# A change to a kernel

A Trainium2 kernel in Tile. Each change is traced through the code before it is run; then its result is given, and at the end why.

## The inputs

From the reference program:

~~~python
D_MODEL = 1024
BATCH = 1
SEQ = 1024
DEPTH = 1
DEC_BATCH = 1
DEC_SEQ = 64
PAST_LEN = 512
CHUNK = 64
D_MIX = D_MODEL
D_SSM = D_MIX // 2
D_POOL = D_MIX - D_SSM
SSM_HEAD_DIM = 64
SSM_HEADS = D_SSM // SSM_HEAD_DIM
SSM_GROUPS = 2
SSM_HPG = SSM_HEADS // SSM_GROUPS
D_STATE = 128
CONV_W = 4
CONV_DIM = D_SSM + 2 * SSM_GROUPS * D_STATE
SSD_BLOCK = CHUNK
POOL_WINDOWS = (2, 4, 8, 16)
N_POOL_GROUPS = len(POOL_WINDOWS)
POOL_GROUP = D_POOL // N_POOL_GROUPS
POOL_HIST = max(POOL_WINDOWS) - 1
D_FF = ((8 * D_MODEL + 2) // 3 + 255) // 256 * 256
D_PLE = 256
IN_COLS = D_SSM + CONV_DIM + SSM_HEADS + D_POOL
EPS = 1e-6
kernel_name = "ssd_pool_hybrid_stream_step"
~~~

The reference program's inputs, by name, type and shape:

~~~text
x_prompt: float32 [1, 1024, 1024]
x_sample: float32 [1, 64, 1024]
state_ssm: float32 [1, 1, 8, 64, 128]
state_conv: float32 [1, 1, 3, 1024]
state_pool: float32 [1, 1, 15, 512]
p_prompt: float32 [1, 1, 1024, 256]
p_sample: float32 [1, 1, 64, 256]
pre_mix_g: float32 [1, 1024]
w_in: float32 [1, 1024, 2056]
conv_w: float32 [1, 4, 1024]
conv_b: float32 [1, 1024]
dt_bias: float32 [1, 8]
a_log: float32 [1, 8]
d_skip: float32 [1, 8]
ssm_norm_g: float32 [1, 512]
pool_w: float32 [1, 4, 128, 128]
pool_b: float32 [1, 4, 128]
pool_scale: float32 [1, 512]
w_out: float32 [1, 1024, 1024]
post_mix_g: float32 [1, 1024]
pre_ffn_g: float32 [1, 1024]
w_gate: float32 [1, 1024, 2816]
w_up: float32 [1, 1024, 2816]
w_down: float32 [1, 2816, 1024]
post_ffn_g: float32 [1, 1024]
w_ple_gate: float32 [1, 1024, 1024]
w_ple_proj: float32 [1, 256, 1024]
ple_norm_g: float32 [1, 1024]
~~~

## The kernel

This version passes the check below. Parts that the changes do not touch are left out, as marked.

~~~python
from contextlib import ExitStack
import concourse.bass as bass
import concourse.tile as tile
from concourse import mybir
from concourse._compat import with_exitstack
F32 = mybir.dt.float32
F32R = mybir.dt.float32r
I32 = mybir.dt.int32
AF = mybir.ActivationFunctionType
ALU = mybir.AluOpType
PSUM = bass.MemoryType.PSUM
P = 128
SEQ = 1024
DEC = 64
T = SEQ + DEC
CH = ((0, 272), (272, 272), (544, 272), (816, 272))
CW = 272
NC = len(CH)
LAST = NC - 1
ORD_X = (0, 1, 2, 3)
ORD_Z = (0, 1, 2, 3)
ORD_F = (0, 1, 2, 3)
ORD_E = (0, 1, 2, 3)
NB_SSD = (3, 5, 7, 9)
POL = (3, 2, 1, 0)
SEQ_IN = '4567pppp'
NZ = 3
XM, XF, XP = 'GGGD', 'GDGD', 'GDDD'
XE = ('AD', 'AD', 'AD', 'AD')
# ... lines 30 to 35 stand in the diff
P_W = 2
P_SSD = 0
P_GATE = 3
P_MIX = 2
P_XP = 3
P_CONV = 3
P_SQ = 1
P_SQM = 0
P_XS = 3
P_SQH = 0
P_DT = 3
P_DTE = 1
# ... lines 48 to 54 stand in the diff
X_LATE = 18
NK = 8
EPS = 1e-6
HIST = 15
CONVW = SEQ + 3 + DEC
EXTW = HIST + SEQ + HIST + DEC
NFF = 22
NSSD = 9
_PCOLS = {}
# ... lines 64 to 76 left out
def chunk_parts(c):
    t0, n = CH[c]
    if c < LAST:
        return ((0, n, 0, t0),)
    return ((0, n - DEC, 0, t0), (n - DEC, DEC, 1, 0))
class Sem:
    def __init__(self, n):
        self.free = n
    def ok(self):
        return self.free > 0
    def take(self):
        assert self.free > 0
        self.free -= 1
    def give(self):
        self.free += 1
class Banks:
    def __init__(self):
        self.order = list(range(8))
        self.pairs = False
        self.held = {}
    @property
    def free(self):
        return len(self.order)
    def ok(self):
        return bool(self.order)
    def ok2(self):
        return any(b ^ 1 in self.order for b in self.order)
    def take(self):
        b = self.order[0]
        if self.pairs:
            b = next((x for x in self.order if x ^ 1 not in self.order), b)
        self.order.remove(b)
        return b
    def take2(self):
        b = min((b for b in (0, 2, 4, 6) if b in self.order and b + 1 in self.order),
                key=lambda b: max(self.order.index(b), self.order.index(b + 1)))
# ... lines 113 to 116 left out
        self.held[id(ap)] = ap, bs
        return ap
    def give(self, ap):
        self.order.extend(self.held.pop(id(ap))[1])
class Slots:
    def __init__(self):
        self.small, self.page, self.held = [], [], {}
    def free(self, page=False):
        return len(self.page) + (0 if page else len(self.small))
    def take(self, name, dtype, page=False):
        q = self.page if page or not self.small else self.small
        slot = q.pop(0)
        pool, tag, width = slot
        t = pool.tile([P, width], dtype, tag=tag, name=name)
        if width > 4 * CW:
            t = t[:, :4 * CW]
        self.held[id(t)] = t, q, slot
        return t
    def give(self, t):
        _, q, slot = self.held.pop(id(t))
        q.append(slot)
class Act:
    def __init__(self, slots, name):
        self.slots = slots
        self.raw = [[slots.take(f"{name}_{s}{h}", F32R, True) for h in range(2)] for s in range(2)]
        self.pages = [[t.rearrange("p (k t) -> p k t", k=4) for t in ts] for ts in self.raw]
    def v(self, s, k, n=None):
        return self.pages[s][k // 4][:, k % 4, :n]
    def give(self):
        for ts in self.raw:
            for t in ts:
                self.slots.give(t)
class Wt:
    def __init__(self, hi, lo, give=None):
        self.t = hi, lo
        self.give = give
    def v(self, s, k):
        return self.t[s][:, k, :]
class At(float):
    pass
class Layout:
    PIECE = 0.92
    def __init__(self):
        self.now = T0
        self.seq = 0
        self.jobs = []
        self.busy = {"A": BA, "D": BD, "G": 0.0}
        self.port = {"E": 0.0, "G": 0.0}
        self.done = 0.0
        self.mem = 0.0
        self.rate = RATE
        self.fill = []
        self.filling = False
    def spawn(self, gen, prio=5):
        self.seq += 1
        job = {"gen": gen, "prio": (prio, self.seq), "t": max(self.now, self.done), "eng": "P", "req": None, "ready": 0.0}
        if self.step(job):
            self.jobs.append(job)
            self.jobs.sort(key=lambda j: j["prio"])
    def step(self, job):
# ... lines 177 to 184 left out
        if not callable(req):
            wait = req[2] if len(req) > 2 else 0
            eng = "D" if req[0] == "E" else req[0]
            job["ready"] = max(job["t"] + (HOP if eng != job["eng"] else HOPS), wait) if isinstance(wait, At) else job["t"] + (0.04 if wait == TW else wait * self.PIECE if wait >= 3 else HOP if eng != job["eng"] else HOPS)
# ... lines 189 to 192 left out
    def tick(self, length=None):
        self.now += (length or self.PIECE / 2)
        far = self.now + AHEAD
        while True:
# ... lines 197 to 231 left out
            start, job = best
# ... lines 233 to 241 left out
    def until(self, cond, what=""):
        n = 0
        while not cond():
            if self.fill and not self.filling and self.fill[0][0]():
                self.filler()
                continue
            self.tick()
            n += 1
            assert n < 500, what
# ... lines 251 to 254 left out
    def drain(self):
        self.until(lambda: not self.jobs, "drain")
@with_exitstack
def trunk(ctx, tc, xT, par, wmix, wdt, poolw, wout, wff, wdn, wpg, wpp, pT, ssm0,
          yT, ssm_o, conv_o, pool_o, h1_d, pool_d, e_d, af_d, ac_d):
    nc = tc.nc
    ve, ac, gp, pe, sy = nc.vector, nc.scalar, nc.gpsimd, nc.tensor, nc.sync
# ... lines 262 to 264 left out
    actp = ctx.enter_context(tc.tile_pool(name="actp", bufs=1))
    slots = Slots()
# ... lines 267 to 275 left out
    lay = Layout()
    spawn, tick, until = lay.spawn, lay.tick, lay.until
    banks = Banks()
# ... lines 279 to 289 left out
    def bankn(q, name):
        if q.n == 2:
            return bank2(name)
        until(banks.ok, name)
        b = banks.take()
        return banks.hold(psall[:, b:b + 1, :CW], b)
# ... lines 296 to 300 left out
    def dma(dst, src, cols):
        sy.dma_start(dst, src)
        return lay.load(cols)
    def dma_add(dst, src, cols):
        gp.dma_start(dst, src, accum_op=ALU.add)
# ... lines 306 to 317 left out
    def sub(eng, lo, src, hi):
        eng.tensor_tensor(lo, src, hi.bitcast(F32), ALU.subtract)
    wsem = Sem(2)
    W = {}
# ... lines 322 to 327 left out
    def wjob(name, src, tag, bufs, ready=None, width=2 * NK * P, raw=None, at=None, free=None, start=None, keep=lambda: 0):
        k = tag_n[tag] = tag_n.get(tag, -1) + 1
        tag_done.setdefault(tag, 0)
        def gen():
# ... lines 332 to 334 left out
            if raw is None:
                yield lambda: wsem.ok() and slots.free() > keep()
                wsem.take()
                rt, raw = small(f"raw_{name}")
                yield ("S", 0, 0)
                at = dma(raw, src, NK * P)
                def free():
                    slots.give(rt)
                    wsem.give()
# ... lines 344 to 372 left out
    def mmt(n):
        return (1.0625 * n + 12) / 2400
    PASSES = ((0, 0), (0, 1), (1, 0))
# ... lines 376 to 382 left out
    def mm3(w, act, L, ks=range(NK)):
        return [(w.v(wi, k), act.v(xi, k, L)) for wi, xi in PASSES for k in ks]
    def run_k(pairs, act, L, have, what):
        left, first = list(range(NK)), True
        while left:
# ... lines 388 to 393 left out
            first = False
            tick(3 * len(pairs) * mmt(L))
    def rstd_job(accs, L, D, name, got, fast=False, rest=None, free=nts.give):
# ... lines 397 to 445 left out
    class Halves:
        def __init__(self, pages):
            self.left, self.halves, self.of, self.stay = pages, [], {}, True
        def ok(self):
            return bool(self.halves) or self.left > 0 and slots.free(True) > 0
        def take(self, name):
            if not self.halves:
                t = slots.take(name, F32, True)
                self.left -= 1
                two = [t[:, 2 * CW * h:2 * CW * h + 2 * CW].rearrange("p (c t) -> p c t", c=2) for h in range(2)]
                for v in two:
                    self.of[id(v)] = t, two
                self.halves.extend(two)
            return self.halves.pop(0)
        def give(self, v):
            self.halves.append(v)
            if not self.stay:
                self.drop()
# ... lines 464 to 471 left out
    n2 = Halves(NN2)
    class SumSq:
        def __init__(self, name, n, then, prio):
            self.name, self.n, self.then, self.prio = name, n, then, prio
            self.acc, self.begun, self.done = None, False, 0
        def add(self, src, used=None):
            spawn(self.job(src, used), self.prio)
        def job(self, src, used):
            first, self.begun = not self.begun, True
            yield lambda: (first or self.acc is not None) and n2.ok()
            sq = n2.take(f"sq_{self.name}")
            yield ("A", 0.65, 1)
            ac.activation(sq, src, AF.Square)
            if used:
                used()
            if first:
                self.acc = sq
            else:
                yield ("E", 0.72)
                ve.tensor_tensor(self.acc, self.acc, sq, ALU.add)
                n2.give(sq)
            self.count()
# ... lines 494 to 503 left out
        def free(self):
            n2.give(self.acc)
    pha = ExitStack()
    keep = pha.enter_context(tc.tile_pool(name="keep", bufs=1, reuse_waits="tile"))
    extp = ctx.enter_context(tc.tile_pool(name="extp", bufs=1, side="right", reuse_waits="tile"))
    class Exts:
        def __init__(self, n):
            self.order, self.held = [f"ext{i}" for i in range(n)], {}
        def ok(self):
            return bool(self.order)
        def give(self, t):
            self.order.append(self.held.pop(id(t))[1])
# ... lines 516 to 521 left out
    erp = early.enter_context(tc.tile_pool(name="erp", bufs=6, side="right", reuse_waits="tile"))
# ... lines 523 to 535 left out
        exts.held[id(t)] = t, tag
# ... lines 537 to 540 left out
    xsem = Sem(6)
# ... lines 542 to 544 left out
    def x_dma(c, k2):
        L = CH[c][1]
        xsem.take()
        raw = erp.tile([P, 2, CW], F32, tag="xr", name=f"xraw{c}_{k2}")
# ... lines 549 to 562 left out
    def dt_evac(ps, c):
        t0, L = CH[c]
# ... lines 565 to 580 left out
        for _, _, used in pair:
# ... lines 582 to 588 left out
        ac.activation(X[c].v(0, k, L), rv, AF.Identity, scale=pcol("pre_mix_g", k))
# ... lines 590 to 612 left out
            (ve if add_e == "D" else gp).tensor_tensor(x_acc[c][:, :L], x_acc[c][:, :L], sq[:, :L], ALU.add)
# ... lines 614 to 618 left out
    def x_rstd(c, acc, fast=False):
        t0, L = CH[c]
# ... lines 621 to 633 left out
    for _ in range(NWARM):
# ... lines 635 to 650 left out
    early_raw[1] = (raw1, dma(raw1, wmix[1], NK * P), lambda: (slots.give(rt1), wsem.give()))
# ... lines 652 to 660 left out
    for i in [1, 2, 3] + MID + [12, 13, 14, 15]:
        r, at, free = early_raw.get(i, (None, None, None))
# ... lines 663 to 691 left out
    def x_job():
        for k2 in range(2):
            x_spawn(ORD_X[1], k2, *xr1[k2], P_XP)
        for c in ORD_X[1:]:
            for k2 in range(2 if c == ORD_X[1] else 0, 4):
                yield xsem.ok
# ... lines 698 to 700 left out
    def proj_evac(ps, c, dst, off_prompt, off_sample, after=None, pre=None):
# ... lines 702 to 725 left out
    def conv_post(i):
        pre = PRE[i]
        dst = xs[:, i] if i < 4 else (bt[:, i - 4] if i < 6 else ct[:, i - 6])
        yield ("A", 1.25, 1)
        ac.activation(dst, pre[:, 0:CONVW], AF.Identity, bias=pcol("conv_b", i), scale=pcol("conv_w", i))
        for w_ in range(1, 4):
# ... lines 732 to 767 left out
    NH = 8 * NSSD
    def ct_(name):
        return keep.tile([P, NH], F32, name=name)
# ... lines 771 to 773 left out
    def pw_job():
        for g in range(2):
            src = pwr[g][:, :2 * P].rearrange("p (g d) -> p g d", g=2)
# ... lines 777 to 783 left out
    def dt_chain():
# ... lines 785 to 794 left out
        s1, s2, s3, s1w = s1w[:, :NH], s2[:, :NH], s3[:, :NH], s1w[:, NH:NH + P]
# ... lines 796 to 807 left out
        ac.activation(s1, s1, AF.Exp, scale=-1.0)
# ... lines 809 to 832 left out
        ve.scalar_tensor_tensor(dta.rearrange(by_c, h=8), dt.rearrange(by_c, h=8), -1.0,
                                ea[:, :8].unsqueeze(1).broadcast_to([P, NSSD, 8]), ALU.mult, ALU.mult)
        for _ in range(2):
# ... lines 836 to 848 left out
        at = dma(ac_d, s1w[:NH], 1)
# ... lines 850 to 864 left out
    def decay(c):
# ... lines 866 to 868 left out
        at = dma(e, ac_d[8 * c:8 * c + 8].partition_broadcast(P), 2 * P)
# ... lines 870 to 876 left out
    def ssd(c):
        sample, first = c == 8, c == 0
        L = DEC if sample else P
        t0 = SEQ + 3 if sample else P * c
# ... lines 881 to 1032 left out
        for c, (t0, L) in enumerate(CH):
# ... lines 1034 to 1082 left out
    zsem = Sem(NZ)
    def z_job(i, c, ps, zz):
        t0, L = CH[c]
        yield zsem.ok
# ... lines 1087 to 1094 left out
        for s, n, v in parts_view(i, c):
            yield ("E", 0.12 + n * 0.00125, 1)
            ve.tensor_tensor(v, v, z[:, s:s + n], ALU.mult)
        zsem.give()
        zz.append(i)
    def gate(c, zz):
        t0, L = CH[c]
        accs = []
        for g in range(2):
# ... lines 1104 to 1110 left out
            yield ("E", 0.45)
            ve.tensor_tensor(acc[:, :L], acc[:, :L], sq[:, :L], ALU.add)
            nts.give()
            accs.append(acc)
        got = []
        yield from rstd_job(accs, L, 256.0, f"g_{c}", got, fast=True, free=lambda: (nts.give(), nts.give()))
        yield lambda: M[c] is not None
# ... lines 1118 to 1125 left out
    def mix_split(c, i):
        for s, n, v in parts_view(i, c):
            yield ("A", 0.12 + n * 0.0012, 1)
            ac.copy(M[c].v(0, i)[:, s:s + n], v)
        for s, n, v in parts_view(i, c):
            yield ("E", 0.12 + n * 0.00125)
            sub(ve, M[c].v(1, i)[:, s:s + n], v, M[c].v(0, i)[:, s:s + n])
        mix_done[c, i] = 1
    def pool_mix(c, i):
        L = CH[c][1]
        yield lambda: ((c, i) in spilled or i in pool_n) and nts.ok()
# ... lines 1137 to 1139 left out
        yield ("S", 0, 3)
        yield from pool_split(c, i, p_, dma(p_[:, :L], pool_d[c][:, i], L))
    def pool_split(c, i, p_, wait=1):
        L = CH[c][1]
        yield ("A", 0.4, wait)
        ac.copy(M[c].v(0, 4 + i, L), p_[:, :L])
        yield ("G", 0.91)
        sub(gp, M[c].v(1, 4 + i, L), p_[:, :L], M[c].v(0, 4 + i, L))
        nts.give()
        mix_done[c, 4 + i] = 1
    for m in range(NK):
        spawn(wjob(f"out_{m}", wout[m], "w" if m < 3 else "pg", 3, start=(lambda: bool(opened)) if m > 4 else None), 3)
    for c in ORD_Z:
# ... lines 1153 to 1162 left out
        M[c] = Act(slots, f"mix{c}")
        for i in range(4):
            spawn(pool_mix(c, i), 2 if c == ORD_Z[0] else 4)
        spawn(gate(c, zz), P_GATE)
    NP = NFF // 2
    FORMS = ("B11", "B21", "T2", "T1", "T3", "T4", "B22")
    MW = {1: ("A11", "B11"), 2: ("A12", "B21"), 3: ("S4", "B22"), 4: ("A22", "T4"),
          5: ("S1", "T1"), 6: ("S2", "T2"), 7: ("S3", "T3")}
# ... lines 1171 to 1178 stand in the diff
        L = CH[c][1]
        flag = []
        used = [0]
        scaled = [0, 0]
        ss2 = SumSq(f"h{c}", 4, lambda: spawn(second(), 0), P_SQH)
        def two(i):
            if XM[i] != "A":
                yield n2.ok
                xr = n2.take(f"xr{c}_{i}")
                yield ("S", 0, 0)
                at = dma(xr, xT[c][:, 2 * i:2 * i + 2], 2 * L)
# ... lines 1190 to 1196 left out
            if XM[i] == "A":
                yield ("S", 0, 0)
                yield ("S", 0, dma_add(v, xT[c][:, 2 * i:2 * i + 2], 2 * L))
            elif XM[i] == "G":
                yield ("G", 1.35, at)
                gp.tensor_tensor(v, v, xr, ALU.add)
            else:
                yield ("E", 0.73, at)
                ve.tensor_tensor(v, v, xr, ALU.add)
            if XM[i] != "A":
                n2.give(xr)
            at = dma(h1_d[c][:, 2 * i:2 * i + 2], v, 2 * L)
            ss2.add(v, lambda: spawn(scale(i, v, at), P_SCL))
        def scale(i, v, at):
            for q in range(2):
                yield ("A", 0.48, at)
# ... lines 1213 to 1232 left out
    def hforms(p):
        raw = {(kh, th): mfp[2 * p + th][kh] for kh in range(2) for th in range(2)}
        b = {key: tiles4(t) for key, t in raw.items()}
        lo = set()
        def form(f, src):
            yield lambda: slots.free(True) >= 2
            ts = [slots.take(f"h{p}_{f}_{s}", F32R, True) for s in range(2)]
            h_need[0] -= 2
            vs = [tiles4(t) for t in ts]
            yield ("A", 1.0, 1)
            ac.copy(vs[0], src)
            def low():
                yield ("E", 1.29)
                sub(ve, vs[1], src, vs[0])
                lo.add(f)
                HF[p][f] = vs, ts
            spawn(low(), 0)
        def add(dst, x, y):
            yield ("E", 1.29)
            ve.tensor_tensor(dst, x, y, ALU.subtract)
        yield lambda: (2 * p, 0) in normed
        yield from form("B11", b[0, 0])
        yield lambda: (2 * p, 1) in normed
        yield from form("B21", b[1, 0])
        yield lambda: (2 * p + 1, 0) in normed and "B11" in lo
        yield from add(b[0, 0], b[0, 1], b[0, 0])
        yield from form("T1", b[0, 0])
        yield lambda: (2 * p + 1, 1) in normed and "T1" in lo
        yield from add(b[0, 0], b[1, 1], b[0, 0])
# ... lines 1262 to 1276 stand in the diff
            ac.activation(mf[:, i % 2 * 2 + q, :], d[:, q, :], AF.Identity, scale=pcol("post_mix_g", 2 * i + q))
        ss.add(d, lambda: banks.give(d))
    class Unit:
        def __init__(self, name, ks, srcs, ready, b, used, keep=False):
# ... lines 1281 to 1287 stand in the diff
            yield lambda: ((not n or late) and rsem.free >= 2
                           and not (n and units[n - 1].keep and not u.keep and len(all_forms) < 7 * n)
                           and slots.free() >= 2 + (h_need[0] if n and not slots.small else 0))
            rsem.take()
            rsem.take()
            ts = [slots.take(f"raw_{u.name}_{h}", F32) for h in range(2)]
            yield ("S", 0, 0)
            vs, at = [], None
            for t, (src, shape) in zip(ts, u.srcs):
                v = t[:, :2 * u.ks * P]
                at = dma(v.rearrange("p (a b n) -> p a b n", b=shape[1], n=P) if len(shape) > 1 else
                         v.rearrange("p (a n) -> p a n", n=P), src, 2 * u.ks * P)
                if len(shape) > 1:
                    v = v.rearrange("p (k h n) -> p h k n", h=2, n=P)
                else:
                    v = v.rearrange("p (h k n) -> p h k n", h=2, n=P)
                vs.append(v)
            u.at = at
            u.a = {"A11": vs[0][:, 0], "A12": vs[0][:, 1], "A21": vs[1][:, 0], "A22": vs[1][:, 1]}
# ... lines 1307 to 1318 stand in the diff
                u.room = [(t, t[:, w * i:w * i + w], left) for i in range(n)]
            t, v, left = u.room.pop(0)
            v = v.rearrange("p (s k n) -> p s k n", s=2, n=P)
            yield ("A", 0.1 + 0.13 * u.ks, u.at)
            ac.copy(v[:, 0], src)
            def give():
# ... lines 1325 to 1347 stand in the diff
        prev = None
        for u in units:
            yield lambda: u.r is not None
# ... lines 1351 to 1357 stand in the diff
            yield from add(u, "A21", "A11", "A21", ALU.subtract)
# ... lines 1359 to 1366 stand in the diff
    class Pass:
        def __init__(self, u, on, ps=(0, 1), last=True, **kw):
            self.u, self.on, self.ps, self.last = u, on, ps, last
# ... lines 1370 to 1375 stand in the diff
        wf, bf = MW[m]
        until(lambda: wf in u.wf, f"{u.name} {wf}")
        until(lambda: all(u.ready(bf, p) for p in q.ps), f"{u.name} {bf}")
        w = u.wf[wf]
        for k in range(u.ks):
            for wi, xi in PASSES:
                for p in q.ps:
                    pe.matmul(d[:, p - q.ps[0], :], w.v(wi, k), u.b(bf, xi, p, k), start=start and not k and not wi and not xi,
                              stop=k == u.ks - 1 and wi == 1, skip_group_check=True)
            tick(3 * q.n * mmt(CW))
        if q.last:
            u.wf.pop(wf).give()
        for p in q.ps:
            u.used(bf, p)
        q.on(q, m)
    A_DONE = {}
    def evac(q, m):
        tA, tD = (0.65, 0.73) if q.n == 2 else (0.42, 0.45)
        sl, pl, gate = q.sl, q.pl, q.gate is None
        def finish(blk, t):
            if gate:
# ... lines 1397 to 1399 left out
                ac.activation(t[:, sl], t[:, sl], AF.Silu)
                q.a[blk] = t
            else:
                yield lambda: blk in q.gate.a
                g = q.gate.a[blk]
                yield ("E", tD)
                ve.tensor_tensor(g[:, sl], g[:, sl], t[:, sl], ALU.mult)
                n2.give(t)
                q.a[blk] = g
        def snap(name):
            if not q.twin:
                yield n2.ok
            t = q.twin.t[name] if q.twin else n2.take(f"n_{q.u.name}_{name}")
            yield ("A", tA, 1)
            ac.copy(t[:, sl], q.Z[:, pl])
# ... lines 1415 to 1428 left out
        def direct():
            if gate:
                if q.twin:
                    yield lambda: "21" in q.twin.a
                else:
                    yield n2.ok
                t = q.twin.a["21"] if q.twin else n2.take(f"n_{q.u.name}_21")
                yield ("A", tA, 1)
                ac.activation(t[:, sl], q.Z[:, pl], AF.Silu)
            else:
                yield lambda: "21" in q.gate.a
                t = q.gate.a["21"]
# ... lines 1441 to 1443 left out
            q.a["21"] = t
        if m in (1, 6, 7):
            spawn(snap({1: "s1", 6: "u2", 7: "u3"}[m]), 0)
        elif m == 2:
            spawn(plus("s1", q.W, "11"), 0)
        elif m == 3:
            spawn(plus("u2", q.X, "12"), 0)
        elif m == 4:
# ... lines 1452 to 1457 stand in the diff
        tA, tD = (0.65, 0.73) if q.n == 2 else (0.42, 0.45)
        lo = set()
        def form(f, t):
            yield lambda: afs.ok() and slots.free(True) >= 1
            afs.take()
            pg = slots.take(f"a{j}_{f}", F32R, True)
            v = pg.rearrange("p (s c t) -> p s c t", s=2, c=2)
            yield ("A", tA, 1)
            ac.copy(v[:, 0, sl], t[:, sl])
            def low():
                yield ("E", tD)
                sub(ve, v[:, 1, sl], t[:, sl], v[:, 0, sl])
                lo.add(f)
                yield ("S", 0, 0)
                dst = af_d[j][FORMS.index(f)].rearrange("p (s c t) -> p s c t", s=2, c=2)
                for s in range(2):
# ... lines 1474 to 1492 stand in the diff
        yield from form("T1", a11)
        yield from add(a12, a22, a12)
        yield from form("T3", a12)
        yield lambda: "B22" in lo
        yield from add(a22, a22, a11)
        yield from form("T2", a22)
        yield lambda: "B21" in lo
        yield from add(a21, a21, a22)
        yield from form("T4", a21)
        for f, t in (("T1", a11), ("T3", a12), ("T2", a22), ("T4", a21)):
            yield lambda: f in lo
            n2.give(t)
    PT = {}
    p_done = set()
# ... lines 1507 to 1515 left out
    def p_piece(c):
        p, th = c // 2, c % 2
        yield n2.ok
        t = n2.take(f"p{c}")
        yield ("S", 0, 0)
        at = dma(t, pT[c], 2 * CW)
        yield ("A", 0.65, at)
        ac.copy(PT[p, 0][1][:, :, th], t)
        yield ("E", 0.73)
        sub(ve, PT[p, 1][1][:, :, th], t, PT[p, 0][1][:, :, th])
        n2.give(t)
        p_done.add(c)
    def proj_ready(c, m):
        return lambda: c in p_done and f"pp{m // 4}" in W and len(banks.order) > 2
    def proj_group(c, m):
        def emit():
            w = getw(f"pp{m // 4}")
            ps = bank(f"ppj{c}_{m}")
            run([(w.v(wi, 2 * (m % 4) + k), PT[c // 2, xi][1][:, k, c % 2]) for wi, xi in PASSES for k in range(2)],
                ps[:, :CW], CW)
            def job():
                yield nts.ok
                e_ = nt(f"e{c}_{m}")
                yield ("A", 0.39, 1)
                ac.copy(e_, ps[:, :CW])
                banks.give(ps)
                yield ("S", 0, 0)
                dma(e_d[c][:, m], e_, CW)
                spawn(give_later(nts, 4), 5)
            spawn(job(), 0)
# ... lines 1546 to 1552 left out
    def h_used(f, p):
        h_left[p, f] -= 1
        if not h_left[p, f]:
            for t in HF[p][f][1]:
                slots.give(t)
    units1 = []
    for j in range(NP):
        for g in range(2):
            units1.append(Unit(f"{'gu'[g]}{j}", 4, [(wff[2 * j + h, g], (8,)) for h in range(2)],
                               lambda f, p: f in HF[p], lambda f, s, p, k: HF[p][f][0][s][:, k, :], h_used, keep=j + g == 0))
    passes = []
    for j in range(NP):
        gate = None
        for ps in ((0,), (1,)) if j == 0 else ((0, 1),):
# ... lines 1567 to 1587 stand in the diff
            for j in js:
                a_left[j, f] -= 1
                if not a_left[j, f]:
                    slots.give(AFT[j, f][0])
                    asem.give()
        return used
    after = [None]
    def accum(q, m):
        tA, tD = (0.65, 0.73) if q.n == 2 else (0.42, 0.45)
        sl, pl, i = q.sl, q.pl, q.i
        def step(h, th, src, flag, give, final):
            v = F[i, th][:, h]
            if (h, th, q.ps) in q.new:
                q.new.remove((h, th, q.ps))
                yield ("A", tA, 1)
                ac.copy(v[:, sl], src[:, pl])
            else:
                yield ("D", tD, 1)
                ve.tensor_tensor(v[:, sl], v[:, sl], src[:, pl], ALU.add)
            if flag:
                q.f.add(flag)
            if give:
                banks.give(src)
            if final and q.final:
                for p in q.ps:
                    after[0](2 * p + th, 2 * i + h)
        args = {1: (0, 0, q.Z, "s1", 0, 0), 2: (0, 0, q.W if m == 2 else None, "", 1, 1), 6: (0, 1, q.Z, "u2", 0, 0),
# ... lines 1615 to 1622 stand in the diff
        js = range(j0, j1)
        u = Unit(f"d{i}_{j0}", j1 - j0, [(wdn[2 * i + h][:, j0:j1], (j1 - j0, 2)) for h in range(2)],
                 lambda f, p, js=js: all((j, f) in AFT for j in js),
                 lambda f, s, p, k, j0=j0: AFT[j0 + k, f][1][:, s, p, :], a_used(js), keep=j0 >= 9)
        units2.append(u)
        passes2.append(Pass(u, accum, i=i, new={(h, th, (0, 1)) for h in range(2) for th in range(2)} if i not in seen else set(),
                            final=j1 == NP))
        seen.add(i)
    tail2 = [q.u for q in passes2[-2:]]
    passes2[-2:] = [Pass(u, accum, (p,), last=p == 1, i=int(u.name[1]), new=set(), final=True) for p in range(2) for u in tail2]
    sums = {}
    begun, outd = [], {}
    def out_tile(c, m):
# ... lines 1636 to 1638 left out
        if m % 4 == 0 and len(mfp.setdefault(c, [])) == m // 4:
            until(lambda: slots.free(True) >= 1, "mf")
            mfp[c].append(slots.take(f"mixf{c}_{m // 4}", F32, True))
# ... lines 1642 to 1649 left out
    banks.pairs = True
    for c in ORD_F:
        L = CH[c][1]
        if c == ORD_F[0]:
            until(lambda: all((ORD_F[0], i) in mix_done for i in (4, 5, 6, 7, 0, 1)), "mix0a")
        else:
            until(lambda: all((c, i) in mix_done for i in range(NK)), f"mix{c}")
        if c == ORD_F[0]:
            held = bank2("po0")
            for m in range(2):
                w = getw(f"out_{m}")
                mms = mm3(w, M[ORD_F[0]], L, ks=(4, 5, 6, 7, 0, 1))
                for i, (lhsT, rhs) in enumerate(mms):
                    pe.matmul(held[:, m], lhsT, rhs, start=i == 0, stop=False)
                    if i % 3 == 2:
                        tick(3 * mmt(L))
            until(lambda: all((ORD_F[0], i) in mix_done for i in range(NK)), "mix0b")
            for m in range(2):
                w = getw(f"out_{m}")
                mms = mm3(w, M[ORD_F[0]], L, ks=(2, 3))
                for i, (lhsT, rhs) in enumerate(mms):
                    pe.matmul(held[:, m], lhsT, rhs, start=False, stop=i == 5)
                tick(6 * mmt(L))
        for m in range(4, NK) if c in begun else range(NK):
            out_tile(c, m)
            if c == ORD_F[0] and m == 3:
                c1 = ORD_F[1]
                begun.append(c1)
                until(lambda: all((c1, i) in mix_done for i in range(NK)), "mix1")
                for m1 in range(4):
                    out_tile(c1, m1)
                until(lambda: len(mix_done) == 8 * NC, "mixall")
                pha.close()
                pgp = ctx.enter_context(tc.tile_pool(name="pgp", bufs=1, reuse_waits="tile"))
                slots.page[:0] = [(pgp, f"g{NPA + i}", 4 * CW) for i in range(NPG)]
                opened.append(1)
                lay.rate = RATE_F
                for c_ in ORD_F[:2]:
                    mfp[c_].append(slots.take(f"mixf{c_}_1", F32, True))
# ... lines 1689 to 1693 left out
        if c == ORD_F[0]:
            spawn(raw_stream(units1 + units2), 1)
            spawn(weight_stream(units1 + units2), 1)
        if c == ORD_F[2]:
            late.append(1)
        if c == ORD_F[1]:
            for q in range(2):
                spawn(wjob(f"pp{q}", wpp[q], "pg", 9), 0)
            spawn(load_p(), 0)
            for c_ in range(NC):
# ... lines 1704 to 1715 stand in the diff
                    ph3[0] = lay.now
                if q is passes[0]:
                    while lay.fill:
                        until(lay.fill[0][0], "fill")
                        if lay.fill:
                            lay.filler()
                if q in passes2 and (q.i, 0) not in F:
                    for th in range(2):
                        until(lambda: slots.free(True) >= 1, "F")
                        F[q.i, th] = slots.take(f"f{q.i}_{th}", F32, True).rearrange("p (h c t) -> p h c t", h=2, c=2)
# ... lines 1726 to 1748 stand in the diff
            if qs and qs[-1] is passes2[-1]:
                banks.pairs = False
            prev = qs
    def fv(c, m):
        return F[m // 2, c % 2][:, m % 2, c // 2, :]
    H2 = [None] * NC
    h2_k = [[] for _ in range(NC)]
    E = [None] * NC
    def fp2(c, i):
        return F[i, c % 2][:, :, c // 2, :]
    def post_ffn(c, ss, prio):
# ... lines 1760 to 1764 left out
        def two(i):
# ... lines 1766 to 1769 left out
            if XF[i] != "A":
                yield n2.ok
                hr = n2.take(f"hr{c}_{i}")
                yield ("S", 0, 0)
                at = dma(hr, h1_d[c][:, 2 * i:2 * i + 2], 2 * L)
# ... lines 1775 to 1777 left out
            if XF[i] == "A":
                yield ("S", 0, 0)
                yield ("S", 0, dma_add(v, h1_d[c][:, 2 * i:2 * i + 2], 2 * L))
            elif XF[i] == "G":
                yield ("G", 1.35, at)
                gp.tensor_tensor(v, v, hr, ALU.add)
            else:
                yield ("E", 0.73, at)
                ve.tensor_tensor(v, v, hr, ALU.add)
            if XF[i] != "A":
                n2.give(hr)
            hi, lo = (H2[c].pages[s_][i // 2][:, i % 2 * 2:i % 2 * 2 + 2] for s_ in range(2))
            yield ("A", 0.65)
            ac.copy(hi, v)
            yield ("E", 0.72)
            sub(ve, lo, v, hi)
# ... lines 1794 to 1800 left out
    def post_ple(c, ss, rest):
        L = CH[c][1]
        flag = []
        yield from rstd_job(ss.halves(), L, 1024.0, f"e{c}", flag, rest=rest, free=lambda x=None: n2.give(ss.acc if x is None else x))
        r = flag[0]
        left = [4]
        how = XP if rest is None else XL
        def two(i):
            e = E[c][i // 2][:, i % 2 * 2:i % 2 * 2 + 2]
            yield ("D", 0.72)
            ve.tensor_tensor(e, e, r[:, :L].unsqueeze(1).broadcast_to([P, 2, L]), ALU.mult)
            if how[i] == "P":
# ... lines 1813 to 1816 left out
                ac.copy(e, yps[i])
                banks.give(yps[i])
            elif how[i] == "G":
                yield ("G", 1.35)
                gp.tensor_tensor(e, e, fp2(c, i), ALU.add)
            else:
                yield ("E", 0.73)
# ... lines 1824 to 1847 left out
    after[0] = f_ready
    for m in range(NK):
        spawn(wjob(f"pg_{m}", wpg[m], "pg", 9, start=lambda: lay.now >= ph3[0],
                   keep=lambda: 0 if H2[ORD_E[0]] else 4), 3)
# ... lines 1852 to 1859 left out
    banks.pairs = True
    for c in ORD_E:
        t0, L = CH[c]
        until(lambda: h2_k[c], f"h2_{c}")
        until(lambda: slots.free(True) >= 2, "E")
        E[c] = [tiles4(slots.take(f"E{c}_{h}", F32, True)) for h in range(2)]
# ... lines 1866 to 1868 left out
        for i in range(4):
# ... lines 1870 to 1875 left out
            def job(i=i, d=d, c=c, e=e, sume=sume, scale=scale):
                yield n2.ok
                sg = n2.take(f"sg{c}_{i}")
                yield ("A", 0.65, 1)
                ac.activation(sg, d, AF.Sigmoid)
                banks.give(d)
                yield lambda: (c, i) in EL
                yield ("E", 0.73, EL[c, i][1])
                ve.tensor_tensor(e, EL[c, i][0], sg, ALU.mult)
                n2.give(EL[c, i][0])
                n2.give(sg)
                sume.add(e, lambda: [spawn(scale(q), 0) for q in range(2)])
# ... lines 1888 to 1937 left out
    lay.drain()
def kernel(**inputs):
# ... lines 1940 to 2006 left out
    h1_d = [nc.dram_tensor(f"h1_{c}_dram", xc[c].shape, F32).ap() for c in range(NC)]
    e_d = [nc.dram_tensor(f"e_{c}_dram", xc[c].shape, F32).ap() for c in range(NC)]
    pool_d = [nc.dram_tensor(f"pool_{c}_dram", (P, 4, n), F32).ap() for c, (_, n) in enumerate(CH)]
    af_d = [nc.dram_tensor(f"af_{j}_dram", (7, P, 4 * CW), F32).ap() for j in range(NFF // 2)]
    ac_d = nc.dram_tensor("ac_dram", (72, P), F32).ap()
# ... lines 2012 to 2026 left out
~~~

## The check

Each version is built for the chip and then run in the instruction-level simulator with its race detector on. The run must end, and the outputs must be finite and agree with the reference within bounds. A version can fail by a data race, a semaphore race, a deadlock, NaN or inf, wrong values, a read of memory that it has not written, or a refusal by the build. The simulator fills memory that was never written with NaN and refuses most reads of bytes that still belong to an earlier tile. Tile gives a tile its slot at its first write; tiles of one tag take their slots in the order in which the code first writes them, while other ready work may be reordered; a deadlock over slots is found when the kernel is built.

## Change 1, to the kernel above

~~~diff
--- before.py
+++ after.py
@@ -30,6 +30,7 @@
 XL = 'GPDD'
 NWARM, LW = 5, 256
 NWF, NAF, NAP, NN2 = 8, 3, 28, 6
+JV, NRAW = 1, 4
 NPA, NPG = 20, 18
 P_POOL = 3
 P_DEC = 4
@@ -48,7 +49,7 @@
 P_DTC = 4
 P_SCL = 0
 FAST_M, FAST_H = (3,), (3,)
-RATE, RATE_F = 500.0, 680.0
+RATE, RATE_F, RATE_2 = 500.0, 680.0, 740.0
 T0, BA, BD = 1.0, 2.0, 6.0
 HOP, HOPS, AHEAD, PLATE, EPSL = 0.2, 0.0, 0.5, 0.1, 0.2
 TW = -1
@@ -1171,8 +1172,9 @@
     mfp = {}
     normed = set()
     HF = [{}, {}]
-    h_left = {(p, f): 2 * NP for p in range(2) for f in FORMS}
+    h_left = {(p, f): 2 * JV if f == "B21" else 2 * NP for p in range(2) for f in FORMS}
     h_need = [28]
+    HV, v_raw, v_left = {}, {}, {f: NP - JV for f in FORMS}
     def tiles4(t):
         return t.rearrange("p (k t) -> p k t", k=4)
     def post_mix(c, mf, ss):
@@ -1262,15 +1264,55 @@
         yield from form("T2", b[0, 0])
         yield from add(b[0, 1], b[1, 1], b[0, 1])
         yield from form("T3", b[0, 1])
+        yield lambda: "T2" in lo
+        yield from add(b[0, 0], b[1, 0], b[0, 0])
+        def free():
+            for f, key in (("T3", (0, 1)), ("T4", (0, 0)), ("B22", (1, 1)), ("B21", (1, 0))):
+                yield lambda: f in lo
+                if f == "B21":
+                    v_raw[p] = raw[key], b[key]
+                else:
+                    slots.give(raw[key])
+        spawn(free(), 0)
+        yield from form("T4", b[0, 0])
+        yield from form("B22", b[1, 1])
+    def vforms():
+        yield lambda: len(v_raw) == 2 and not h_left[0, "B21"] and not h_left[1, "B21"]
+        b = {(kh, p): v_raw[p][1][:, 2 * kh:2 * kh + 2] for kh in range(2) for p in range(2)}
+        lo = set()
+        def form(f, src):
+            yield lambda: slots.free(True) >= 1
+            pg = slots.take(f"hv_{f}", F32R, True)
+            v = pg.rearrange("p (s k t) -> p s k t", s=2, k=2)
+            yield ("A", 0.65, 1)
+            ac.copy(v[:, 0], src)
+            def low():
+                yield ("E", 0.73)
+                sub(ve, v[:, 1], src, v[:, 0])
+                lo.add(f)
+                HV[f] = v, pg
+            spawn(low(), 2)
+        def add(dst, x, y):
+            yield ("E", 0.73)
+            ve.tensor_tensor(dst, x, y, ALU.subtract)
+        yield from form("B11", b[0, 0])
+        yield from form("B21", b[1, 0])
+        yield lambda: "B11" in lo
+        yield from add(b[0, 0], b[0, 1], b[0, 0])
+        yield from form("T1", b[0, 0])
+        yield lambda: "T1" in lo
+        yield from add(b[0, 0], b[1, 1], b[0, 0])
+        yield from form("T2", b[0, 0])
+        yield from add(b[0, 1], b[1, 1], b[0, 1])
+        yield from form("T3", b[0, 1])
         yield lambda: "B21" in lo
         yield from add(b[1, 0], b[1, 0], b[0, 0])
-        def free():
-            for f, key in (("T2", (0, 0)), ("T3", (0, 1)), ("T4", (1, 0)), ("B22", (1, 1))):
-                yield lambda: f in lo
-                slots.give(raw[key])
-        spawn(free(), 0)
         yield from form("T4", b[1, 0])
+        yield lambda: "T4" in lo and "T2" in lo
+        slots.give(v_raw[0][0])
         yield from form("B22", b[1, 1])
+        yield lambda: "B22" in lo and "T3" in lo
+        slots.give(v_raw[1][0])
     def out_evac(c, i, d, mf, ss):
         for q in range(2):
             yield ("A", 0.49, 1)
@@ -1281,7 +1323,15 @@
             self.name, self.ks, self.srcs, self.ready, self.b, self.used = name, ks, srcs, ready, b, used
             self.keep = keep
             self.wf, self.lo, self.r, self.room, self.forms = {}, set(), None, [], 0
-    rsem, wfs = Sem(4), Sem(NWF)
+            self.v, self.vg = False, None
+    class Quad:
+        def __init__(self, g, u):
+            self.name, self.ks, self.keep, self.of = f"v{u.name}", 2, False, (g, u)
+            self.wf, self.lo, self.room, self.forms = {}, set(), [], 0
+        def begin(self):
+            self.at = 0
+            self.a = {f"A{m + 1}{k + 1}": self.of[m].a["A12"][:, 2 * k:2 * k + 2] for m in range(2) for k in range(2)}
+    rsem, wfs = Sem(NRAW), Sem(NWF)
     all_forms, late = [], []
     def raw_stream(units):
         for n, u in enumerate(units):
@@ -1307,12 +1357,13 @@
             u.r = ts
     def weight_stream(units):
         def form(u, f, src):
-            if not u.keep:
+            quad = isinstance(u, Quad)
+            if not u.keep and not quad:
                 yield wfs.ok
                 wfs.take()
             if not u.room:
                 yield lambda: slots.free() >= 1 + (h_need[0] if u is not units[0] and not slots.small else 0)
-                t, w, n = slots.take(f"w_{u.name}_{f}", F32R), 2 * u.ks * P, 4 // u.ks if u.keep else 1
+                t, w, n = slots.take(f"w_{u.name}_{f}", F32R), 2 * u.ks * P, 4 // u.ks if u.keep or quad else 1
                 n = min(n, 7 - u.forms)
                 u.forms += n
                 left = [n]
@@ -1325,23 +1376,32 @@
                 left[0] -= 1
                 if not left[0]:
                     slots.give(t)
-                if not u.keep:
+                if not u.keep and not quad:
                     wfs.give()
             def low():
                 yield ("E", 0.15 + 0.134 * u.ks)
                 sub(ve, v[:, 1], src, v[:, 0])
                 u.lo.add(f)
                 u.wf[f] = Wt(v[:, 0], v[:, 1], give)
-                all_forms.append(f)
+                if not quad:
+                    all_forms.append(f)
                 for n, fs in enumerate((("S2", "S4"), ("S3", "S1"))):
                     if f in fs and all(x in u.lo for x in fs):
-                        slots.give(u.r[n])
+                        if quad:
+                            slots.give(u.of[n].r[0])
+                        elif n or not u.v:
+                            slots.give(u.r[n])
+                        else:
+                            continue
                         rsem.give()
             spawn(low(), 1)
         def add(u, dst, x, y, op):
             yield ("E", 0.15 + 0.135 * u.ks, 1)
             ve.tensor_tensor(u.a[dst], u.a[x], u.a[y], op)
         def last(u):
+            if u.v:
+                yield from form(u, "S4", u.a["A11"])
+                return
             yield lambda: "A12" in u.lo
             yield from add(u, "A12", "A12", "A11", ALU.subtract)
             yield from form(u, "S4", u.a["A12"])
@@ -1351,7 +1411,8 @@
             yield from form(u, "A11", u.a["A11"])
             if prev and not prev.keep:
                 yield from last(prev)
-            yield from form(u, "A12", u.a["A12"])
+            if not u.v:
+                yield from form(u, "A12", u.a["A12"])
             yield from form(u, "A22", u.a["A22"])
             yield lambda: "A22" in u.lo
             yield from add(u, "A22", "A21", "A22", ALU.add)
@@ -1359,8 +1420,29 @@
             yield lambda: "A11" in u.lo
             yield from add(u, "A11", "A22", "A11", ALU.subtract)
             yield from form(u, "S2", u.a["A11"])
+            if u.v:
+                yield lambda: "S2" in u.lo
+                yield from add(u, "A11", "A12", "A11", ALU.subtract)
+            v = u.vg
+            if v:
+                v.begin()
+                for f in ("A11", "A12", "A22"):
+                    yield from form(v, f, v.a[f])
+                yield lambda: "A22" in v.lo
+                yield from add(v, "A22", "A21", "A22", ALU.add)
+                yield from add(v, "A21", "A11", "A21", ALU.subtract)
+                yield lambda: "A11" in v.lo
+                yield from add(v, "A11", "A22", "A11", ALU.subtract)
             yield from form(u, "S1", u.a["A22"])
+            if v:
+                yield from form(v, "S2", v.a["A11"])
+                yield from form(v, "S1", v.a["A22"])
             yield from form(u, "S3", u.a["A21"])
+            if v:
+                yield from form(v, "S3", v.a["A21"])
+                yield lambda: "A12" in v.lo
+                yield from add(v, "A12", "A12", "A11", ALU.subtract)
+                yield from form(v, "S4", v.a["A12"])
             if u.keep:
                 yield from last(u)
             prev = u
@@ -1370,6 +1452,7 @@
             self.n = len(ps)
             self.sl, self.pl = slice(ps[0], ps[-1] + 1), slice(0, self.n)
             self.f, self.t = set(), {}
+            self.v, self.first = None, False
             self.__dict__.update(kw)
     def product(q, m, d, start):
         u = q.u
@@ -1452,6 +1535,46 @@
             spawn(direct(), 0)
         if m == 1 and not gate:
             spawn(aforms(q), 2)
+    def vproduct(q, m):
+        wf, bf = MW[m]
+        d = q.W[:, 0 if m in (1, 6, 7, 4) else 1, :]
+        until(lambda: wf in q.v.wf, f"{q.v.name} {wf}")
+        until(lambda: bf in HV, f"{q.v.name} {bf}")
+        if m in V_AFTER:
+            until(lambda: V_AFTER[m] in q.vd, f"{q.v.name} v{V_AFTER[m]}")
+        w, b = q.v.wf[wf], HV[bf][0]
+        for k in range(2):
+            for wi, xi in PASSES:
+                pe.matmul(d, w.v(wi, k), b[:, xi, k, :], start=m in (1, 2, 5) and not k and not wi and not xi,
+                          stop=k == 1 and wi == 1, skip_group_check=True)
+            tick(3 * mmt(CW))
+        q.v.wf.pop(wf).give()
+        v_left[bf] -= 1
+        if not v_left[bf]:
+            slots.give(HV[bf][1])
+        def job():
+            t = (q.gate if m in (1, 2, 6, 3) else q).t["s1"][:, 0 if m in (1, 2, 4) else 1]
+            yield lambda: "s1" in q.f
+            yield ("D", 0.45, 1)
+            ve.tensor_tensor(t, t, d, ALU.add)
+            q.vd.add(m)
+            if len(q.vd) == 7:
+                banks.give(q.W)
+            if m in (1, 2, 6, 3) and q.vd >= {1, 2, 6, 3}:
+                t = q.gate.t["s1"]
+                yield ("A", 0.65)
+                ac.activation(t, t, AF.Silu)
+                q.gate.a["11"] = t
+            if m in (4, 5, 7) and q.vd >= {4, 5, 7}:
+                t = q.t["s1"]
+                yield lambda: "11" in q.gate.a
+                g = q.gate.a["11"]
+                yield ("E", 0.73)
+                ve.tensor_tensor(g, g, t, ALU.mult)
+                n2.give(t)
+                q.a["11"] = g
+        spawn(job(), 0)
+    V_AFTER = {6: 1, 5: 2, 7: 6, 3: 5, 4: 7}
     afs = Sem(NAF)
     def aforms(q):
         j, sl = q.j, q.sl
@@ -1474,19 +1597,19 @@
                     dma(dst[:, s, sl], v[:, s, sl].bitcast(F32), q.n * CW)
                 A_DONE[j, f] = A_DONE.get((j, f), 0) + q.n
                 t0 = lay.now
-                yield lambda: lay.now >= t0 + 4
+                yield lambda: lay.now >= t0 + (4 if j < NP - 1 else 10)
                 slots.give(pg)
                 afs.give()
             spawn(low(), 2)
         def add(dst, x, y):
             yield ("E", tD)
             ve.tensor_tensor(dst[:, sl], x[:, sl], y[:, sl], ALU.subtract)
-        yield lambda: "11" in q.a
-        yield from form("B11", q.a["11"])
-        yield lambda: "22" in q.a
-        yield from form("B22", q.a["22"])
-        yield lambda: "21" in q.a
-        yield from form("B21", q.a["21"])
+        for f, k in (("B11", "11"), ("B22", "22"), ("B21", "21"))[1 if q.v else 0:]:
+            yield lambda: k in q.a
+            yield from form(f, q.a[k])
+        if q.v:
+            yield lambda: "11" in q.a
+            yield from form("B11", q.a["11"])
         yield lambda: "12" in q.a and "B11" in lo
         a11, a12, a21, a22 = (q.a[k] for k in ("11", "12", "21", "22"))
         yield from add(a11, a12, a11)
@@ -1567,21 +1690,27 @@
             gate = Pass(units1[2 * j], evac, ps, last=ps[-1] == 1, j=j, gate=None, a={}, twin=gate)
             passes.append(gate)
         passes.append(Pass(units1[2 * j + 1], evac, j=j, gate=gate, a={}, twin=None))
+        if j >= JV:
+            gate.first = True
+            for u in units1[2 * j:2 * j + 2]:
+                u.v = True
+            u.vg = passes[-1].v = Quad(*units1[2 * j:2 * j + 2])
+            passes[-1].vd = set()
     F = {}
     AFT, a_left = {}, {}
     asem = Sem(NAP)
-    f_need = [8 - 2 * min(j, 4) for j in range(NP)]
     def a_stream():
         for j in range(NP):
             yield lambda: not j or units2[j].r is not None
             for n, f in enumerate(FORMS):
-                yield lambda: asem.ok() and slots.free(True) > (4 if not j else f_need[j]) and A_DONE.get((j, f)) == 2 and (not j and len(A_DONE) > 35 or lay.now >= ph2[0] - 30)
+                yield lambda: asem.ok() and slots.free(True) > (4 if not j else 8 - len(F)) and A_DONE.get((j, f)) == 2 and (not j and len(A_DONE) > 35 or lay.now >= ph2[0] - 30)
                 asem.take()
                 pg = slots.take(f"al{j}_{f}", F32R, True)
-                yield ("S", 0, 0)
-                dma(pg.bitcast(F32), af_d[j][n], 4 * CW)
+                yield ("S", 0, a_at[-4] if len(a_at) >= 4 else 0)
+                a_at.append(dma(pg.bitcast(F32), af_d[j][n], 4 * CW))
                 a_left[j, f] = 8
                 AFT[j, f] = pg, pg.rearrange("p (s c t) -> p s c t", s=2, c=2)
+    a_at = []
     ph2, ph3 = [1e9], [1e9]
     def a_used(js):
         def used(f, p):
@@ -1615,8 +1744,7 @@
                 5: (1, 1, q.X if m == 5 else None, "x1", 0, 0), 7: (1, 1, q.Z, "u3", 0, 1),
                 4: (1, 0, q.Z, "", 1, 1), 3: (0, 1, q.X if m == 3 else None, "", 1, 1)}[m]
         spawn(step(*args), 0)
-    WINDOWS = [(1, 0, 1), (2, 0, 2), (3, 0, 3), (0, 0, 4), (1, 1, 5), (2, 2, 6), (3, 3, 7), (0, 4, 8),
-               (1, 5, 9), (2, 6, 9), (3, 7, 11), (0, 8, 11), (1, 9, 11), (2, 9, 11)]
+    WINDOWS = [(1,0,1),(2,0,2),(3,0,3),(0,0,4),(1,1,5),(2,2,6),(3,3,7),(0,4,8),(1,5,9),(2,6,9),(3,7,11),(0,8,11),(1,9,11),(2,9,11)]
     units2, passes2 = [], []
     seen = set()
     for i, j0, j1 in WINDOWS:
@@ -1704,12 +1832,16 @@
                 for m in range(NK):
                     lay.fill.append((proj_ready(c_, m), proj_group(c_, m)))
     spawn(hforms(1), 0)
+    if JV < NP:
+        spawn(vforms(), 2)
     spawn(a_stream(), 1)
     def ffn():
         groups = [[q] for q in passes + passes2[:-4]] + [passes2[-4:-2], passes2[-2:], []]
         prev = []
         for qs in groups:
             for q in qs:
+                if q is passes[-4]:
+                    lay.rate = RATE_2
                 if q is passes[-1]:
                     ph2[0] = lay.now + 21
                 if q is passes2[-5]:
@@ -1726,23 +1858,36 @@
                 q.Z = bankn(q, f"z_{q.u.name}")
                 product(q, 1, q.Z, True)
             for q in prev:
+                if q.v:
+                    vproduct(q, 4)
                 until(lambda: "u3" in q.f, "u3")
                 product(q, 4, q.Z, False)
             for q in prev:
                 until(lambda: "x1" in q.f, "x1")
                 product(q, 3, q.X, False)
             for q in qs:
-                q.W = bankn(q, f"w_{q.u.name}")
-                product(q, 2, q.W, True)
+                if not q.v and not q.first:
+                    q.W = bankn(q, f"w_{q.u.name}")
+                    product(q, 2, q.W, True)
             for q in qs:
                 until(lambda: "s1" in q.f, "s1")
                 product(q, 6, q.Z, False)
+                if q.v:
+                    q.W = bankn(q, f"w_{q.u.name}")
+                    vproduct(q, 1)
+                    vproduct(q, 2)
             for q in qs:
                 q.X = bankn(q, f"x_{q.u.name}")
                 product(q, 5, q.X, True)
+                if q.v:
+                    vproduct(q, 6)
+                    vproduct(q, 5)
             for q in qs:
                 until(lambda: "u2" in q.f, "u2")
                 product(q, 7, q.Z, False)
+                if q.v:
+                    vproduct(q, 7)
+                    vproduct(q, 3)
             if qs and qs[-1] is passes[-1]:
                 n2.stay = False
                 n2.drop()
~~~

### Trace

1. Hunks in order.
- Constants: `JV, NRAW = 1, 4`, `RATE_2`.
- `h_left` for "B21" becomes `2 * JV` = 2; new `HV`, `v_raw`, `v_left` = 10 each.
- `hforms`: T4 goes into `b[0, 0]`; `raw[1, 0]` is kept for `vforms`, which builds seven one-page forms.
- `Quad`, `weight_stream`: units with `u.v` drop form A12, keep `u.r[0]`, build S4 in `a["A11"]`; seven quad forms.
- `vproduct`: accumulates in `q.W[:, 0]` and `q.W[:, 1]`, adds into the `t["s1"]` tiles.
- `aforms`: B11 comes after B22 and B21 for `q.v`; later give for j = 10.
- `a_stream`: room test `8 - len(F)`, model pacing `a_at`.
- `WINDOWS`: same values.
- `ffn`: product 2 skipped for j ≥ 1; vproducts in order 1, 2, 6, 5, 7, 3, 4.

2. `hforms` algebra. `add` is x − y. T1 = B12 − B11, T2 = B22 − T1, T3 = B22 − B12. The old T4 was B21 − T2, and `add(b[0, 0], b[1, 0], b[0, 0])` gives the same. Is `b[0, 0]` overwritten while T2's low half still reads it? `yield lambda: "T2" in lo` precedes the add. `raw[0, 0]` is given only after "T4" is in `lo`. `raw[1, 0]` stays untouched B21 and is handed over after "B21" in `lo`.

3. Missing block. Product 2 is A12·B21: K rows 512–1023, token chunk 2p, p = 0, 1, once for gate and once for up. The quad arranges M as {gate, up}, K as two halves of 2 tiles, N as p. `self.of[m].a["A12"][:, 2 * k:2 * k + 2]` is [P, 2, 128]; `v_raw[p][1][:, 2*kh:2*kh+2]` is [P, 2, 272]. Outputs: C11 = gate p0, C12 = gate p1, C21 = up p0, C22 = up p1.

4. `vforms` repeats the old `hforms` sequence: T4 = `b[1, 0]` − `b[0, 0]`, after "B21" in `lo`. `v_raw[0][0]` holds `b[0,0]` and `b[1,0]`, and is given after T4 and T2. `v_raw[1][0]` holds `b[0,1]` and `b[1,1]`, and is given after B22 and T3. The page view is 2·2·272 = 1088 = 4·CW. `h_left` B21: at j = 0 the gate passes (0,), (1,) and the up pass (0,1) call `used` twice per p, so the count reaches 0 exactly, frees two pages per p and opens `vforms`.

5. Unit weights under `u.v`. S1 = A21 + A22 lands in A22, S3 = A11 − A21 in A21, S2 = S1 − A11 in A11. After "S2" in `u.lo`, `add(u, "A11", "A12", "A11")` gives A12 − S2 = S4, formed later in `last`. A12 stays intact. Is the gate's A12 read after the quad overwrites it? The gate's add is issued in the gate's trip, the quad's in the up unit's trip; the up unit's add precedes `v.begin()`. `last(gate)` reads only A11. The quad writes only inside the A12 regions.

6. Quad weights. The sequence matches the unit's with ks = 2. `v.a["A21"]` is not formed before being overwritten, as intended; `v.a["A12"]` is overwritten after "A12" in `v.lo`. Room: w = 512, n = 2, so four slots hold 2+2+2+1 forms.

7. Raw release. The quad's n = 0 test (S2, S4) gives the gate's `r[0]`; gate S4 was spawned in `last(prev)` much earlier, though no explicit wait names it. The n = 1 test (S3, S1) gives the up unit's `r[0]`, which also holds `u.a["A11"]` = S4 of up. That form is issued only in `last(u)`, during the next unit's trip, after `form(next, "A11")`. Is the slot retaken before that read is traced?

8. Timing of step 7. After quad S3 the stream does add, quad S4 and next A11 (waiting on `wfs.ok`), then `last(up)`, which needs another `wfs` token. `rsem` count: gate j and up j hold 4. Gate `r[1]` returns 1 early; quad (S3,S1) returns a second, together with the up `r[0]` slot. `raw_stream` can then take two slots for gate j+1 at once. That is certain to come before `last(up)`, since `last(up)` waits for `u.r` of gate j+1, which requires those two tokens or later ones. The other candidates: up `r[1]` returns a token after up S1 and S3 lows, just before quad S3. So gate j+1's raws can start on gate `r[1]` plus up `r[1]`, slightly earlier. Then quad n = 1 and n = 0 return two more tokens, and up j+1's raws load while up j's S4 may be unread.

9. Which slot gets taken? `give` appends to the queue's end and `take` pops the front, so the reuse distance is the number of free slots ahead. Between the give of up `r[0]` and `last(up)` come these takes: quad S4 (one slot), raws of up j+1 (two), next A11 (one), up S4's own destination (one), and possibly gate j+1's raws: five to seven from `small` when it is non-empty. Demand on it: 4 raws, up to 8 weight forms, plus 4 new quad slots. The size of `small` is set in left-out lines. If `small` was empty at the give and the slot came from it, the next `take` (`self.page if page or not self.small else self.small`) returns exactly that slot. If it came from `page`, other streams pop that queue too. Over ten trips a retake before `last(up)` looks likely.

10. Consequence. A new tile of that tag in a `bufs=1` pool is written earlier in the trace than the remaining reads of the old tile. The old tile's release depends on all its accessors, `ac.copy(v[:, 0], src)` and `sub` of S4 included, so the new tile's first write waits for them. If the new tile is a raw of up j+1, written by DMA, it merely waits, provided S4's own slot does not depend on it. If it is quad S4, next A11 or S4's own destination, a cycle can form; the last is certain, as `ac.copy` would need the slot it reads. For the others, up S4 could go first only if ready work on its engine may be reordered.

11. Correction check on step 7: the n = 1 pair for the quad is ("S3", "S1") with `u.of[1].r[0]`, and `last` for non-keep units is indeed deferred (`if prev and not prev.keep`). No line orders the give after up's "S4". The exposure stands; its effect depends on unseen slot counts.

12. `vproduct` PSUM. Bank 0 runs P1 (start), +P6, +P7, +P4; bank 1 runs P2 (start), P5 (start), +P3. C11 = P1 + P2; C12 = (P1+P6) + (P5+P3); C22 = P5 + (P1+P6+P7); C21 = P1+P6+P7+P4. These match the `accum` table, and the selectors for `t` match. The two groups lie in separate banks, which the Trainium skill's page "PSUM — Partial Sum Buffer" requires for two open `first_mm` groups on the same quadrants. `V_AFTER` traces each read before the next write to its bank. `q.W` is given after 7 reads.

13. The `s1` tiles. `plus("s1", ..)` no longer runs; `"s1" in q.f` of up implies the gate's flag, awaited before the gate's product 6. The tail of `snap` is left out. `aforms` waits for "11" after "22" and "21", and vproduct 4 needs no `afs` token. `n2` holds 12 halves; `s1` tiles live longer, the total cannot be formed.

14. `8 - len(F)` falls by 2 per F pair; `a_at` only paces the model.

15. Weighing. Algebra, shapes and banks close. The one open point is the early give of up `r[0]` before its S4 read. Tile's release covers that read, so wrong data is not expected; a deadlock needs a retake by a dependent tile, possible but not shown. The riskiest access is `form(u, "S4", u.a["A11"])`, protected by the FIFO `q.append(slot)` and the tile release. The forecast is a pass, with a build deadlock the main alternative.

Verdict before the run: it passes the check (chance of passing: 60 in 100).

### Result

The version deadlocked.

~~~text
DeadlockException: Deadlock detected!
Tile raw_d0_0_1_10199 (needed by I-10201, InstDMACopy from kernel.py::303) is waiting for a slot of tag 'g4' of pool 'actp' (bufs=1); all of that tag's slots are held by h1_T4_1_5001.
Tile raw_g2_0_5542 (needed by I-5544, InstDMACopy from kernel.py::303) is waiting for a slot of tag 'm3' of pool 'actp' (bufs=1); all of that tag's slots are held by raw_u1_0_5163.
Tile al0_B11_9676 (needed by I-9678, InstDMACopy from kernel.py::303) is waiting for a slot of tag 'g6' of pool 'actp' (bufs=1); all of that tag's slots are held by h0_B11_0_4126.
Tile raw_d3_0_1_10019 (needed by I-10021, InstDMACopy from kernel.py::303) is waiting for a slot of tag 'g15' of pool 'actp' (bufs=1); all of that tag's slots are held by hv_T3_5371.
Tile al0_B22_9896 (needed by I-9911, InstDMACopy from kernel.py::303) is waiting for a slot of tag 'g21' of pool 'pgp' (bufs=1); all of that tag's slots are held by h1_T1_0_4897.
Tile al0_B21_9849 (needed by I-9851, InstDMACopy from kernel.py::303) is waiting for a slot of tag 'g1' of pool 'actp' (bufs=1); all of that tag's slots are held by h1_T2_0_4947.
Tile al0_T1_9860 (needed by I-9861, InstDMACopy from kernel.py::303) is waiting for a slot of tag 'ext1' of pool 'extp' (bufs=1); all of that tag's slots are held by hv_B21_5152.
Tile raw_g3_0_6007 (needed by I-6009, InstDMACopy from kernel.py::303) is waiting for a slot of tag 'm2' of pool 'actp' (bufs=1); all of that tag's slots are held by raw_u2_0_5594.
Tile al0_T2_9857 (needed by I-9859, InstDMACopy from kernel.py::303) is waiting for a slot of tag 'g22' of pool 'pgp' (bufs=1); all of that tag's slots are held by hv_B11_5141.
If the tiles on a line above must be live at the same time, raise bufs= for their tag or give some of them another tag.
  line 2157, in kernel: with tile.TileContext(nc) as tc:
~~~

## Trying a fix

Step 7 found it. `raw_g2_0` waits in 'm3' for `raw_u1_0`, and `raw_g3_0` in 'm2' for `raw_u2_0`: both holders are an up unit's `r[0]`, given with S4 unread. The give needs both the quad's pair and the unit's "S4".

~~~diff
--- before.py
+++ after.py
@@ -1389,9 +1389,12 @@
                     if f in fs and all(x in u.lo for x in fs):
                         if quad:
-                            slots.give(u.of[n].r[0])
-                        elif n or not u.v:
-                            slots.give(u.r[n])
+                            o, h, ok = u.of[n], 0, "S4" in u.of[n].lo
                         else:
+                            o, h, ok = u, n, True
+                            if u.v and not n:
+                                ok = all(x in u.v.lo for x in (("S2", "S4"), ("S3", "S1"))[u.v.of.index(u)])
+                        if not ok:
                             continue
+                        slots.give(o.r[h])
                         rsem.give()
             spawn(low(), 1)
@@ -1693,7 +1696,8 @@
         if j >= JV:
             gate.first = True
+            passes[-1].v = Quad(*units1[2 * j:2 * j + 2])
             for u in units1[2 * j:2 * j + 2]:
-                u.v = True
-            u.vg = passes[-1].v = Quad(*units1[2 * j:2 * j + 2])
+                u.v = passes[-1].v
+            u.vg = passes[-1].v
             passes[-1].vd = set()
     F = {}
~~~

Whichever of the two reads ends last gives `r[0]` and its token, once, so no later tile can take the slot ahead of S4. Gate `r[0]`, gate `r[1]` and up `r[1]` still return three tokens, enough for the next gate unit; up S4 then returns the one that completes the next up unit's pair. The risk is a changed order of slots, or a second deadlock among the other waiting tiles, whose lines look like consequences. A pass is somewhat more likely than not. Chance of passing: 68 in 100.

The patched version passed the check.

The run confirms that holding up `r[0]` until S4 is read removes the deadlock, with the quad path kept; it was not run on a chip, and does not name the closing edge. The patch cures the fault. It gives up the early load: the last raw token of up j+1's pair now comes after up j's S4. The gate's `r[0]` got the same test, which no run tried alone.

## Why change 1 failed

The deciding rule is in the code: `give` only puts the slot back on a Python list, while by Tile's rule a tile's release depends on all its accessors, those written after the give included. A give written before a slot's last read is therefore safe only if that read does not come to depend on the tile that takes the slot; giving after both last readers are written rules that out. In the kernel before the change, `slots.give(u.r[n])` for n = 0 waited for "S4" in `u.lo`, and S4 was the last reader. Which edge closes the cycle is not named. Likely S4 is held behind the next gate's A11 copy; the slot lists stand in left-out lines, so this stays an inference.

On a chip. The build stops while the instructions are being ordered, so no program exists and nothing reaches a chip.

The trace in hindsight. Steps 7 and 11 found the early give; steps 8 and 10 passed over gate j+1's raws as the retaker, although step 8 rightly placed them before `last(up)`. Step 8 assumed "gate j+1's raws can start on gate `r[1]` plus up `r[1]`", taking the available tokens for a prompt load. The wait in `raw_stream` also needs `slots.free() >= 2`, and quad S1's form precedes up S3's, with quad S3 directly after, so the give of up `r[0]` falls close by.

Step 10 said a raw written by DMA "merely waits" and, among the raws, examined only up j+1's, though step 9 listed gate j+1's. `form(u, "A11", u.a["A11"])` stands before `last(prev)`, so the next gate's load feeds an instruction written ahead of S4. Step 10 also counted on reordering ("up S4 could go first"); the deadlock shows that reordering did not free the slot.

Step 9 could not count the "reuse distance", yet itself called a retake likely. Step 15 then named `q.append(slot)` and the tile release as protection; the release is the wait that takes part in the deadlock.

To carry over. When a change gives a slot a second last reader, check that its hand-written give waits for both. If a give precedes a read still to be written, test each possible retaker for whether code written before that read depends on it.
